# Two-layer GELU MLP using Strassen-Winograd block matrix products

A Trainium2 kernel in Tile, and a series of changes to it. Each change is traced through the code, then its result is given.

The kernel computes GELU(x·w1 + b1)·w2 for 8192 rows, in eight superblocks of 1024 rows. Each unit forms a 2×2-block product from seven smaller ones, `p1` to `p7`. `period(i, j, fill)` interleaves `p1`, `p5`, `p6` and `p2` of the current unit `i` with `p7`, `p3` and `p4` of the previous unit `j`, and calls `fill(1)` to `fill(6)` between them to issue loads, stores and VectorE sums. Nearly all SBUF data are views of one F16 `arena`, whose bytes are reused by offset for weights, transposed x, block sums and results. Inside `tc.manual_schedule()` instructions stand in the order in which the code issues them, and tracked dependencies over overlapping bytes order the engines, so a view is right when its bytes are rewritten only after the last read in that order.

## The inputs

The reference program's inputs, by name, type and shape:

~~~text
x: float32 [16, 512, 768]
w1: float32 [768, 3072]
b1: float32 [3072]
w2: float32 [3072, 768]
~~~

## The kernel

This version passes the check below.

~~~python
from contextlib import ExitStack
import concourse.bass as bass
import concourse.tile as tile
from concourse import bass_utils, mybir
from concourse._compat import with_exitstack
from concourse.masks import make_identity
FP32 = mybir.dt.float32
F16 = mybir.dt.float16
P = 128
ADD = mybir.AluOpType.add
SUB = mybir.AluOpType.subtract
GELU = mybir.ActivationFunctionType.Gelu
PSUM = bass.MemoryType.PSUM
B11, B21, T1, B22, T3, T2, T4 = range(7)
RAW = {B11: (0, 0), T1: (0, 1), B21: (1, 0), B22: (1, 1)}
@with_exitstack
def kernel_body(
    ctx: ExitStack,
    tc: tile.TileContext,
    x: bass.AP,
    w1: bass.AP,
    b1: bass.AP,
    w2: bass.AP,
    out: bass.AP,
):
    nc = tc.nc
    B, M, K = x.shape
    H = w1.shape[1]
    N = w2.shape[1]
    R = B * M
    SB = 1024
    RH = SB // 2
    nsb = R // SB
    KQ = K // P // 2
    NH = H // P // 2
    N2 = N // 2
    NU = RH // P
    xr = x.rearrange("b (s p) k -> p (b s) k", p=P)
    orr = out.rearrange("b (s p) n -> p (b s) n", p=P)
    w1r = w1.rearrange("(kc p) c -> p kc c", p=P)
    w2r = w2.rearrange("(hc s p) n -> p s hc n", s=2, p=P)
    NQ = NH // 2
    N4 = N2 // 2
    FQ = 2 * N4
    wp = ctx.enter_context(tc.tile_pool(name="wp", bufs=1))
    pp = ctx.enter_context(tc.tile_pool(name="pp", bufs=1, space=PSUM))
    dp = ctx.enter_context(tc.tile_pool(name="dp", bufs=1, space=bass.MemoryType.DRAM))
    w1s = [dp.tile([P, 7 * KQ * P], F16, name=f"w1s{n}") for n in range(NH)]
    w2s = {(p, q): dp.tile([P, NQ, N4], F16, name=f"w2s{p}{q}")
           for p in range(1, 8) for q in range(1, 8)}
    ONE = 2
    WB = NQ * N4
    SBUFS = NH * RH
    LB = NQ * 2 * P
    RING = 10
    PAR = 2 * RH * N2 // P
    GR = 4 * NH * RH
    XT_N, XS_N = 4 * KQ * RH, 3 * KQ * RH
    WT_N = 7 * KQ * P
    W2_N = 2 * NH * N4
    GS_N = NH * P
    o_pw = 2 * GR
    o_wt = o_pw + 3 * 1024
    o_tmp = o_wt + 3 * WT_N
    o_x0 = o_tmp + 8 * RH
    o_x1 = o_x0 + W2_N + 2 * GS_N + W2_N
    o_w2 = o_x1 + XT_N + XS_N
    o_ring = o_wt + 2 * WT_N
    o_sum = o_ring + RING * WB
    o_lev = o_sum + 2 * SBUFS
    o_par = o_lev + 8 * LB
    assert XT_N + XS_N <= o_x1 - o_x0 and 2 * GS_N + PAR <= XT_N and W2_N <= XS_N
    assert 2 * XT_N + XS_N + 2 * WT_N + 3 * K <= GR
    arena = wp.tile([P, max(o_w2 + 4 * W2_N, o_par + 4 * PAR)], F16, name="arena")
    def cut(off, n, pattern=None, **dims):
        ap = arena[:, off:off + n]
        return ap.rearrange(pattern, **dims) if pattern else ap
    def halves(off):
        return [cut(off + h * (GR // 2), GR // 2, "p (c a r) -> p c a r", c=NH, a=2)
                for h in range(2)]
    Gs = [halves(0), halves(GR)]
    def g_of(sb):
        return Gs[min(sb, 1)]
    def xt_at(off):
        return cut(off, XT_N, "p (a c r) -> p a c r", a=2, c=2 * KQ)
    def xs_at(off):
        return [cut(off + k * (XS_N // 3), XS_N // 3, "p (c r) -> p c r", c=KQ)
                for k in range(3)]
    XTs = {0: xt_at(o_x0), 1: xt_at(o_x1)}
    XSs = {0: xs_at(o_x0 + XT_N), 1: xs_at(o_x1 + XT_N)}
    for sb in range(2, nsb):
        XTs[sb] = xt_at(sb % 2 * XT_N)
        XSs[sb] = xs_at(2 * XT_N)
    def wt_at(off):
        return cut(off, WT_N)
    def w1_raw(wt):
        return wt[:, 0:4 * KQ * P].rearrange("p (k c) -> p k c", c=2 * P)
    def w1_op(wt, slot):
        raw = wt[:, 0:4 * KQ * P].rearrange("p (a k b c) -> p a b k c", a=2, k=KQ, b=2)
        if slot in RAW:
            return raw[:, RAW[slot][0], RAW[slot][1]]
        return wt[:, slot * KQ * P:(slot + 1) * KQ * P].rearrange("p (k c) -> p k c", c=P)
    o_wt2 = 2 * XT_N + XS_N
    wt_own = [wt_at(o_wt + k * WT_N) for k in range(3)]
    W2P = 2 * W2_N
    o_far = [o_w2 + W2P, o_w2 + W2P + WT_N, o_w2 + W2P + 2 * WT_N, o_w2 + W2P - WT_N]
    slots = dict(enumerate([wt_at(o_wt + k * WT_N) for k in range(3)] + [wt_at(o) for o in o_far]))
    slots.update({7: slots[0], 8: slots[1], 9: slots[2], 10: slots[3], 11: slots[4]})
    wt_late = [wt_at(o_wt2), wt_at(o_wt2 + WT_N)] + wt_own[:2]
    xh_late = [cut(o_wt2 + 2 * WT_N + k * K, K) for k in range(3)]
    pws = [cut(o_pw + k * 1024, 1024).bitcast(FP32) for k in range(3)]
    ring = [cut(o_ring + k * WB, WB, "p (c n) -> p c n", c=NQ) for k in range(RING)]
    GA, GB = [cut(o_sum + k * SBUFS, SBUFS, "p (c r) -> p c r", c=NH) for k in range(2)]
    lev = [[cut(o_lev + (4 * b + k) * LB, LB, "p (c r) -> p c r", c=NQ) for k in range(4)]
           for b in range(2)]
    lev0 = [cut(o_par + PAR + k * LB, LB, "p (c r) -> p c r", c=NQ) for k in range(4)]
    par = [cut(o_par + k * PAR, PAR).bitcast(FP32).rearrange(
        "p (r t h n) -> p r t h n", r=2, t=2, h=2) for k in range(4)]
    def tmp_at(off):
        return cut(off, 4 * RH).bitcast(FP32).rearrange("p (a r) -> p a r", a=2)
    tmps = [tmp_at(o_par + 3 * k * PAR) for k in range(2)]
    tmps0 = [tmp_at(o_lev + 4 * k * RH) for k in range(2)]
    tmps1 = [tmp_at(o_tmp + 4 * k * RH) for k in range(2)]
    o_stage = o_wt + 2 * WT_N
    stage = [cut(o_stage + k * WB, WB, "p (c n) -> p c n", c=NQ)
             for k in range((o_x0 - o_stage) // WB)]
    w2rows = [cut(o_w2 + k * W2P, W2P, "p (c n) -> p c n", c=NH) for k in range(2)]
    w2v = {}
    for k, pair in enumerate(((B11, T3), (B21, B22))):
        for m, slot in enumerate(pair):
            w2v[slot] = w2rows[k][:, :, m * N2:(m + 1) * N2].rearrange("p c (h n) -> p h c n", h=2)
    for slot, off in ((T2, o_x0), (T1, o_x0 + W2_N + 2 * GS_N), (T4, o_x1 + XT_N)):
        w2v[slot] = cut(off, W2_N, "p (h c n) -> p h c n", h=2, c=NH)
    GS = [cut(o, GS_N, "p (c r) -> p c r", c=NH)
          for o in (o_x0 + W2_N, o_x0 + W2_N + GS_N, o_x1, o_x1 + GS_N)]
    osbs = [cut(o, PAR).bitcast(FP32).rearrange("p (a n) -> p a n", a=2)
            for o in (o_wt, o_x1 + 2 * GS_N)]
    par1, par4 = [cut(o, PAR).bitcast(FP32).rearrange("p (r t h n) -> p r t h n", r=2, t=2, h=2)
                  for o in (o_wt, o_x1 + 2 * GS_N)]
    par11 = cut(o_w2, W2P).bitcast(FP32).rearrange("p (c n) -> p c n", c=NH)[:, 0:8, 0:N4].rearrange(
        "p (r t h) n -> p r t h n", r=2, t=2)
    osbs1 = [cut(XT_N + k * PAR, PAR).bitcast(FP32).rearrange("p (a n) -> p a n", a=2)
             for k in range(2)]
    def lev_strip(c, r):
        return [Gs[0][k // 2][:, c:c + NQ, k % 2, r:r + 2 * P] for k in range(4)]
    b1t = wp.tile([P, 2 * NH], FP32, name="b1t")
    ident = wp.tile([P, P], F16, name="ident")
    bX = [pp.tile([P, 512], FP32, name=f"bX{k}") for k in range(2)]
    bY = [pp.tile([P, 512], FP32, name=f"bY{k}") for k in range(2)]
    bZ = pp.tile([P, 512], FP32, name="bZ")
    bW = pp.tile([P, 512], FP32, name="bW")
    bT = [pp.tile([P, 2 * KQ, P], F16, name=f"bT{k}") for k in range(2)]
    with tc.manual_schedule():
        soon, queue, late, slow = [], [], [], []
        def tt(o, a, b, op):
            nc.vector.tensor_tensor(out=o, in0=a, in1=b, op=op)
        def later(n, f, q=None):
            (queue if q is None else q).append((70 + n * 0.52, f))
        def sums(ns):
            for q in (soon, queue):
                while q and ns >= q[0][0] * 0.6:
                    ns -= q[0][0]
                    q.pop(0)[1]()
        def flush(q):
            while q:
                q.pop(0)[1]()
        wts = {}
        def hi_of(n):
            sb, k = divmod(n, NH)
            return k if sb < ONE else k // 2 + NQ * (k % 2)
        def load_wt(n):
            hi = hi_of(n)
            if n >= NH:
                wts[n] = wt_late[n % 4]
                nc.sync.dma_start(out=wts[n], in_=w1s[hi][:])
                return
            wts[n] = slots[n]
            nc.gpsimd.dma_start(out=w1_raw(wts[n]), in_=w1r[:, :, 2 * hi * P:2 * (hi + 1) * P])
        def keep(n):
            nc.sync.dma_start(out=w1s[hi_of(n)][:], in_=wts[n])
        def prep_wt(n):
            o = {s: w1_op(wts[n], s) for s in range(7)}
            for d, a, b in ((T3, B22, T1), (T1, T1, B11), (T2, B22, T1), (T4, B21, T2)):
                later(KQ * P, lambda d=d, a=a, b=b: tt(o[d], o[a], o[b], SUB), soon)
        def load_w2(k, c0, c1):
            nc.gpsimd.dma_start(out=w2rows[k][:, c0:c1, :], in_=w2r[:, k, c0:c1, :])
        W2C = 3
        def prep_w2(d, c, q):
            a, b = {T1: (T3, B11), T2: (B22, T1), T3: (B22, T3), T4: (B21, T2)}[d]
            o = [w2v[s][:, :, c:c + W2C, :] for s in (d, a, b)]
            later(2 * W2C * N4, lambda: tt(*o, SUB), q)
        SLOT = {1: B11, 2: B21, 3: B22, 4: T4, 5: T1, 6: T2, 7: T3}
        staged = [0]
        puts, raws = [], []
        def quarters(p):
            w = w2v[SLOT[p]]
            return w[:, 0, 0:NQ, :], w[:, 1, 0:NQ, :], w[:, 0, NQ:NH, :], w[:, 1, NQ:NH, :]
        def split_w2(p, t=None, q=None):
            b11, b12, b21, b22 = quarters(p)
            def put(q, src):
                nc.sync.dma_start(out=w2s[p, q][:], in_=src)
            if t is None:
                t = {n: stage[(staged[0] + k) % len(stage)] for k, n in enumerate((7, 5, 6, 4))}
                staged[0] += 4
            for n, a, b in ((7, b22, b12), (5, b12, b11), (6, b22, t[5]), (4, b21, t[6])):
                def f(n=n, a=a, b=b):
                    tt(t[n], a, b, SUB)
                    puts.append(lambda: put(n, t[n]))
                later(WB, f, slow if q is None else q)
            return t
        def raw_w2(p):
            b11, _, b21, b22 = quarters(p)
            for n, b in ((1, b11), (2, b21), (3, b22)):
                raws.append(lambda p=p, n=n, b=b: nc.sync.dma_start(out=w2s[p, n][:], in_=b))
        ORDER = (1, 6, 2, 7, 5, 4, 3)
        w2_order = [(ORDER[0], q) for q in (1, 2, 5, 6)]
        for i in range(1, 8):
            for d, q in ((0, 1), (1, 7), (0, 5), (1, 3), (0, 6), (1, 4), (0, 2)):
                if 0 <= i - d < 7:
                    w2_order.append((ORDER[i - d], q))
        w2_at = {pq: n for n, pq in enumerate(w2_order)}
        def ring_of(sb, n):
            return ring[((sb - ONE) * 49 + n) % RING]
        def load_ring(sb, n):
            if n < 49 and sb < nsb:
                nc.sync.dma_start(out=ring_of(sb, n), in_=w2s[w2_order[n]][:])
        xhs = {}
        def xh_of(sb, t):
            if sb < ONE:
                return cut(sb * GR + GR // 2 + t * K, K)
            return xh_late[t % 3]
        def load_x(sb, t):
            xhs[t] = xh_of(sb, t)
            nc.gpsimd.dma_start(out=xhs[t], in_=xr[:, sb * 8 + t, :])
        def xT_of(sb, t):
            return XTs[sb][:, t // NU, :, (t % NU) * P:(t % NU + 1) * P]
        def transpose_dma(sb, t):
            nc.sync.dma_start_transpose(out=xT_of(sb, t), in_=xhs[t])
        def copy_halves(out, in_):
            for c in (slice(0, KQ), slice(KQ, 2 * KQ)):
                nc.scalar.copy(out=out[:, c, :], in_=in_[:, c, :])
        def transpose_pe(sb, t, copy=nc.scalar.copy):
            for kc in range(2 * KQ):
                nc.tensor.transpose(out=bT[t % 2][:, kc, :], in_=xhs[t][:, kc * P:(kc + 1) * P],
                                    identity=ident[:])
            copy(out=xT_of(sb, t), in_=bT[t % 2][:])
        def blocks(sb):
            XT = XTs[sb]
            return [XT[:, a, c:c + KQ, :] for a in range(2) for c in (0, KQ)]
        def x_sums(sb, q, r=slice(0, RH), ks=range(4)):
            A11, A12, A21, A22 = [a[:, :, r] for a in blocks(sb)]
            S1, S2, S4 = [a[:, :, r] for a in XSs[sb]]
            n = KQ * len(range(RH)[r])
            ops = ((S1, A21, A22, ADD), (S2, S1, A11, SUB), (A21, A11, A21, SUB), (S4, A12, S2, SUB))
            for k in ks:
                later(n, lambda k=k: tt(*ops[k]), q)
        def g_sum(k, U, c0=0, c1=NH, q=None):
            G1, G2 = g_of(U // NU)
            r = slice(U % NU * P, (U % NU + 1) * P)
            g11, g21 = G1[:, c0:c1, 0, r], G1[:, c0:c1, 1, r]
            g12, g22 = G2[:, c0:c1, 0, r], G2[:, c0:c1, 1, r]
            s = [t[:, c0:c1, :] for t in GS]
            a, b, op = ((g21, g22, ADD), (s[0], g11, SUB), (g11, g21, SUB), (g12, s[1], SUB))[k]
            later((c1 - c0) * P, lambda: tt(s[k], a, b, op), q)
        G1, G2 = Gs[1]
        OPERAND = {1: G1[:, :, 0, :], 2: G2[:, :, 0, :], 3: GB, 4: G2[:, :, 1, :],
                   5: GA, 6: GB, 7: G1[:, :, 1, :]}
        def half_sums(c, ks=(0, 1, 2)):
            g11, g21, g22 = G1[:, c, 0, :], G1[:, c, 1, :], G2[:, c, 1, :]
            n = len(range(NH)[c]) * RH
            for k in ks:
                o, a, b, op = ((GA[:, c, :], g21, g22, ADD), (GB[:, c, :], GA[:, c, :], g11, SUB),
                               (g21, g11, g21, SUB))[k]
                later(n, lambda o=o, a=a, b=b, op=op: tt(o, a, b, op))
        def s4_sum(r, h):
            c, rr = slice(h * NQ, (h + 1) * NQ), slice(r * 2 * P, (r + 1) * 2 * P)
            later(NQ * 2 * P, lambda: tt(GB[:, c, rr], G2[:, c, 0, rr], GB[:, c, rr], SUB))
        def lev_of(i):
            return lev[(i - 1) % 2] if i else lev0
        def lev_sums(i, c0=0, c1=NQ, ks=(0, 1, 2, 3), q=None, p=None, levs=None):
            A = OPERAND[ORDER[i] if p is None else p]
            a11, a12 = A[:, c0:c1, 0:2 * P], A[:, NQ + c0:NQ + c1, 0:2 * P]
            a21, a22 = A[:, c0:c1, 2 * P:RH], A[:, NQ + c0:NQ + c1, 2 * P:RH]
            s = [t[:, c0:c1, :] for t in (lev_of(i) if levs is None else levs)]
            for k in ks:
                a, b, op = ((a21, a22, ADD), (s[0], a11, SUB), (a11, a21, SUB),
                            (a12, s[1], SUB))[k]
                later((c1 - c0) * 2 * P, lambda k=k, a=a, b=b, op=op: tt(s[k], a, b, op), q)
        class Unit1:
            F = RH
            C = KQ
            def __init__(self, g, sb, k):
                self.g, self.sb, self.k = g, sb, k
                self.hi = hi_of(sb * NH + k)
                self.wt = wts[k if sb < ONE else sb * NH + k]
                self.G = g_of(sb)
                self.XS = XSs[sb]
            def mm(self, p, dst, first, c0, c1):
                A11, A12, A21, A22 = blocks(self.sb)
                a, slot = {1: (A11, B11), 2: (A12, B21), 3: (self.XS[2], B22), 4: (A22, T4),
                           5: (self.XS[0], T1), 6: (self.XS[1], T2), 7: (A21, T3)}[p]
                for c in range(c0, c1):
                    nc.tensor.matmul(out=dst[:, 0:RH], lhsT=w1_op(self.wt, slot)[:, c, :],
                                     rhs=a[:, c, :], start=first and c == 0,
                                     stop=c == self.C - 1, skip_group_check=True)
            def alloc(self):
                self.tmp = (tmps1 if self.sb < ONE else
                            tmps0 if self.sb > ONE and self.k < 4 else tmps)[self.g % 2]
            def c12(self):
                return self.tmp[:, 0, :]
            def c22(self):
                return self.tmp[:, 1, :]
            def right_done(self):
                hi = self.hi
                nc.scalar.activation(out=self.G[1][:, hi, :, :], in_=self.tmp, func=GELU,
                                     bias=b1t[:, 2 * hi + 1:2 * hi + 2])
            def left_done(self, row, bank):
                hi = self.hi
                nc.scalar.activation(out=self.G[0][:, hi, row, :], in_=bank[:, 0:RH], func=GELU,
                                     bias=b1t[:, 2 * hi:2 * hi + 1])
        class Unit2:
            F = N2
            C = NH
            def __init__(self, g, sb, u):
                self.g, self.sb, self.u = g, sb, u
                self.lean = sb > 0
                self.o = (osbs1 if self.lean else osbs)[u % 2]
            def mm(self, p, dst, first, c0, c1):
                if self.lean and p in (1, 2, 4):
                    return
                r = slice(self.u * P, (self.u + 1) * P)
                G1, G2 = g_of(self.sb)
                w = w2v[SLOT[p]]
                for c in range(c0, c1):
                    a = {1: G1[:, c, 0, r], 2: G2[:, c, 0, r], 4: G2[:, c, 1, r],
                         3: GS[3][:, c, :], 5: GS[0][:, c, :], 6: GS[1][:, c, :],
                         7: GS[2][:, c, :]}[p]
                    nc.tensor.matmul(out=dst[:, 0:N2], lhsT=a, rhs=w[:, :, c, :],
                                     start=first and c == 0, stop=c == self.C - 1,
                                     skip_group_check=True)
            def alloc(self):
                pass
            def rows(self, o):
                return o[:, self.u // 2, self.u % 2].rearrange("p h n -> p (h n)")
            def c12(self):
                return self.o[:, 0, N2:N]
            def c22(self):
                return self.o[:, 1, N2:N]
            def right_done(self):
                c0 = N2 if self.lean else 0
                nc.sync.dma_start(out=orr[:, self.sb * 8 + self.u, c0:N], in_=self.o[:, 0, c0:N])
            def left_done(self, row, bank):
                if self.lean and row == 0:
                    return
                if self.lean:
                    tt(self.o[:, 1, 0:N2], bank[:, 0:N2], self.rows(par4), ADD)
                else:
                    nc.scalar.copy(out=self.o[:, row, 0:N2], in_=bank[:, 0:N2])
                if row == 1:
                    nc.sync.dma_start(out=orr[:, self.sb * 8 + NU + self.u, :],
                                      in_=self.o[:, 1, :])
        units3 = {}
        class Unit3:
            F = FQ
            C = 2 * NQ
            def __init__(self, g, sb, i):
                self.g, self.sb, self.i = g, sb, i
                self.p = ORDER[i]
                units3[self.p] = self
                add, dst = {1: (None, 0), 6: (0, 1), 2: (0, 0), 7: (1, 2), 5: (None, 3),
                            3: (1, 1), 4: (2, 0)}[self.p]
                self.add = None if add is None else par[add]
                self.dst = par[dst]
                self.alloc = lambda: None
            def mm(self, q, dst, first, c0, c1, ts=(0, 1)):
                A = OPERAND[self.p]
                s = lev_of(self.i)
                n = w2_at[self.p, q]
                w = ring_of(self.sb, n)
                for c in range(NQ):
                    for t in ts:
                        r = slice(t * P, (t + 1) * P)
                        rr = slice((2 + t) * P, (3 + t) * P)
                        a = {1: A[:, c, r], 2: A[:, NQ + c, r], 4: A[:, NQ + c, rr],
                             3: s[3][:, c, r], 5: s[0][:, c, r], 6: s[1][:, c, r],
                             7: s[2][:, c, r]}[q]
                        nc.tensor.matmul(out=dst[:, t * N4:(t + 1) * N4], lhsT=a,
                                         rhs=w[:, c, :],
                                         start=first and c == 0 and t == ts[0],
                                         stop=c == NQ - 1, skip_group_check=True)
                load_ring(self.sb, n + RING)
            def last(self, banks):
                for t in range(2):
                    self.mm(4, banks[t], True, 0, self.C, (t,))
                    o = self.dst[:, 1, t, 0, :]
                    tt(o, banks[t][:, t * N4:(t + 1) * N4], o, ADD)
                    nc.sync.dma_start(out=orr[:, self.sb * 8 + 2 + t, N2:N2 + N4], in_=o)
            def quarter(self, o, r, h):
                return o[:, r, :, h, :]
            def bank(self, b):
                return b[:, 0:FQ].rearrange("p (t n) -> p t n", t=2)
            def c12(self):
                return self.quarter(self.dst, 0, 1)
            def c22(self):
                return self.quarter(self.dst, 1, 1)
            def right_done(self):
                pass
            def store(self, r):
                bottom, right = {2: (0, 0), 3: (0, 1), 4: (1, 0), 5: (1, 1)}[self.p]
                s0 = self.sb * 8 + bottom * NU + 2 * r
                eng = nc.sync if self.sb + 1 == nsb and self.p != 2 else nc.gpsimd
                eng.dma_start(out=orr[:, s0:s0 + 2, right * N2:(right + 1) * N2],
                              in_=self.dst[:, r].rearrange("p t h n -> p t (h n)"))
            def store_quarter(self, r, h):
                s0 = self.sb * 8 + 2 * r
                c0 = N2 + h * N4
                nc.sync.dma_start(out=orr[:, s0:s0 + 2, c0:c0 + N4], in_=self.dst[:, r, :, h, :])
            @property
            def ends(self):
                return self.sb + 1 == nsb and self.p == ORDER[-1]
            def left_done(self, row, bank):
                o = self.quarter(self.dst, row, 0)
                if self.add is None:
                    nc.scalar.copy(out=o, in_=self.bank(bank))
                else:
                    nc.vector.tensor_tensor(out=o, in0=self.bank(bank),
                                            in1=self.quarter(self.add, row, 0), op=ADD)
                if row == 1:
                    self.finish()
            def finish(self):
                if not self.ends and self.p in (2, 3, 4):
                    self.store(0)
                    self.store(1)
                if self.p == 5:
                    for r in range(2):
                        later(2 * N2, lambda r=r: tt(par[1][:, r], par[1][:, r], par[3][:, r],
                                                     ADD), soon)
            def c22_sum(self, r):
                tt(par[3][:, r], par[2][:, r], par[3][:, r], ADD)
                self.store(r)
        class UnitH(Unit3):
            def __init__(self, g, sb, m):
                self.g, self.sb, self.p = g, sb, HYBRID[m]
                self.lev, self.w = hyb_lev[m], dict(hyb_w[self.p])
                b11, _, b21, b22 = quarters(self.p)
                self.w.update({1: b11, 2: b21, 3: b22})
                self.add = par1 if self.p == 2 else None
                self.dst = {1: par1, 4: par4, 2: par11}[self.p]
                self.alloc = lambda: None
            def mm(self, q, dst, first, c0, c1):
                A, s = OPERAND[self.p], self.lev
                for c in range(NQ):
                    for t in range(2):
                        r = slice(t * P, (t + 1) * P)
                        rr = slice((2 + t) * P, (3 + t) * P)
                        a = {1: A[:, c, r], 2: A[:, NQ + c, r], 4: A[:, NQ + c, rr],
                             3: s[3][:, c, r], 5: s[0][:, c, r], 6: s[1][:, c, r],
                             7: s[2][:, c, r]}[q]
                        nc.tensor.matmul(out=dst[:, t * N4:(t + 1) * N4], lhsT=a,
                                         rhs=self.w[q][:, c, :],
                                         start=first and c == 0 and t == 0,
                                         stop=c == NQ - 1, skip_group_check=True)
            def finish(self):
                if self.p == 2:
                    for n in range(NU):
                        nc.gpsimd.dma_start(
                            out=orr[:, self.sb * 8 + n, 0:N2].rearrange("p (h n) -> p h n", h=2),
                            in_=self.dst[:, n // 2, n % 2])
        HYBRID = (1, 4, 2)
        hyb_lev = [lev_strip(0, 0), lev_strip(NQ, 0), lev_strip(0, 2 * P)]
        hyb_w = {}
        def wb_at(off):
            return cut(off, WB, "p (c n) -> p c n", c=NQ)
        def p1(u, c0, c1):
            u.mm(1, bX[u.g % 2], True, c0, c1)
        def copy_xy(u):
            if isinstance(u, Unit2) and u.lean:
                nc.scalar.copy(out=bY[u.g % 2][:, 0:u.F], in_=u.rows(par1))
                return
            nc.scalar.copy(out=bY[u.g % 2][:, 0:u.F], in_=bX[u.g % 2][:, 0:u.F])
        def add_c22(u):
            w = u.pw[0]
            if isinstance(u, Unit3):
                nc.vector.tensor_tensor(out=u.c22(), in0=u.bank(bY[u.g % 2]), in1=u.bank(w), op=ADD)
            else:
                nc.vector.tensor_tensor(out=u.c22(), in0=bY[u.g % 2][:, 0:u.F],
                                        in1=w[:, 0:u.F], op=ADD)
        def p7(u):
            u.mm(7, bY[u.g % 2], False, 0, u.C)
            add_c22(u)
            if isinstance(u, Unit3) and u.ends:
                u.store_quarter(1, 1)
                u.left_done(1, bY[u.g % 2])
        def p5(u):
            u.mm(5, bW, True, 0, u.C)
            w = pws[u.g % 2]
            nc.scalar.copy(out=w[:, 0:u.F], in_=bW[:, 0:u.F])
            u.pw = [w, w]
            if isinstance(u, Unit3) and u.add is not None:
                u.pw[0] = pws[2]
                nc.vector.tensor_tensor(out=u.bank(u.pw[0]), in0=u.bank(bW),
                                        in1=u.quarter(u.add, 1, 1), op=ADD)
        def p3(u):
            u.mm(3, bZ, False, 0, u.C)
            w = u.pw[1]
            if isinstance(u, Unit3):
                nc.vector.tensor_tensor(out=u.c12(), in0=u.bank(bZ), in1=u.bank(w), op=ADD)
                if u.ends:
                    u.store(0)
            else:
                nc.vector.tensor_tensor(out=u.c12(), in0=bZ[:, 0:u.F], in1=w[:, 0:u.F], op=ADD)
        def p4(u):
            if isinstance(u, Unit3) and u.ends:
                u.last(bX)
                return
            u.mm(4, bY[u.g % 2], False, 0, u.C)
            u.left_done(1, bY[u.g % 2])
        def p6(u):
            u.mm(6, bY[u.g % 2], False, 0, u.C)
            on_act = isinstance(u, Unit3) or (isinstance(u, Unit2) and u.lean) or (isinstance(u, Unit1) and u.sb >= ONE and u.g % 2)
            if isinstance(u, Unit3) and u.add is not None:
                nc.vector.tensor_tensor(out=u.bank(bZ), in0=u.bank(bY[u.g % 2]),
                                        in1=u.quarter(u.add, 0, 1), op=ADD)
            elif on_act:
                nc.scalar.copy(out=bZ[:, 0:u.F], in_=bY[u.g % 2][:, 0:u.F])
            else:
                nc.vector.tensor_copy(out=bZ[:, 0:u.F], in_=bY[u.g % 2][:, 0:u.F])
        def p2(u):
            u.mm(2, bX[u.g % 2], False, 0, u.C)
            u.alloc()
            u.left_done(0, bX[u.g % 2])
        def period(i, j, fill):
            if isinstance(j, Unit1) and isinstance(i, Unit3):
                p1(i, 0, i.C)
                copy_xy(i)
                p7(j)
                fill(1)
                p3(j)
                j.right_done()
                p2(i)
                fill(2)
                p5(i)
                fill(3)
                p4(j)
                fill(4)
                p6(i)
                fill(5)
                fill(6)
                return
            if i:
                p1(i, 0, i.C)
                copy_xy(i)
            lean = isinstance(j, Unit2) and j.lean and isinstance(i, Unit2)
            if lean:
                p5(i)
            if j:
                p7(j)
            fill(1)
            if i and not lean:
                p5(i)
            fill(2)
            if j:
                p3(j)
            fill(3)
            if i:
                p6(i)
            if j:
                j.right_done()
            fill(4)
            if j:
                p4(j)
            fill(5)
            if i:
                p2(i)
            fill(6)
        xf = cut(GR, 8 * K).bitcast(FP32).rearrange("p (t k) -> p t k", t=4)
        wf = cut(GR + 8 * K, 8 * KQ * P).bitcast(FP32).rearrange("p (k c) -> p k c", c=2 * P)
        bf = cut(GR + 8 * K + 8 * KQ * P, 2 * P).bitcast(FP32)[0:2 * NH, :]
        idf = cut(GR + 8 * K + 8 * KQ * P + 2 * P, 2 * P).bitcast(FP32)
        assert 8 * K + 8 * KQ * P + 4 * P <= GR // 2
        for t in range(4):
            nc.sync.dma_start(out=xf[:, t, :], in_=xr[:, t, :])
        wts[0] = slots[0]
        for half in range(2):
            r = slice(half * KQ, (half + 1) * KQ)
            nc.sync.dma_start(out=wf[:, r, :], in_=w1r[:, r, 0:2 * P])
        nc.scalar.dma_start(out=bf, in_=b1.rearrange("(hc p) -> hc p", p=P))
        zero = XTs[1][:, 0]
        nc.vector.memset(zero[:, 0, :], 0.0)
        nc.scalar.activation(out=zero[:, 1, 0:1], in_=zero[:, 0, 0:1], func=GELU)
        make_identity(nc, ident[:])
        make_identity(nc, idf)
        nc.gpsimd.tensor_copy(out=xh_of(0, 4)[:, 0:1], in_=xf[:, 0, 0:1])
        load_wt(1)
        for t in range(4, 8):
            load_x(0, t)
        for n in range(2, 4):
            load_wt(n)
        def spin(n):
            for k in range(n):
                nc.tensor.matmul(out=(bX[1], bY[1])[k % 2][:], lhsT=zero[:, 0, 0:P], rhs=zero[:, 0, :],
                                 start=True, stop=True, skip_group_check=True)
        spin(9)
        for t in range(4):
            xhs[t] = xh_of(0, t)
            nc.vector.tensor_copy(out=xhs[t], in_=xf[:, t, :])
            transpose_pe(0, t, copy_halves if t == 3 else nc.scalar.copy)
            if t == 0:
                nc.tensor.transpose(out=bW[:, 0:2 * NH], in_=bf, identity=idf[0:2 * NH, 0:2 * NH])
                nc.scalar.copy(out=b1t[:], in_=bW[:, 0:2 * NH])
            spin(2)
        for r, c in ((slice(0, KQ), slice(0, P)), (slice(0, KQ), slice(P, 2 * P)),
                     (slice(KQ, 2 * KQ), slice(0, 2 * P))):
            nc.vector.tensor_copy(out=w1_raw(wts[0])[:, r, c], in_=wf[:, r, c])
        banks = {(0, 0): (bX[0], bY[0]), (1, 0): (bX[1], bY[1]),
                 (0, 1): (bW, bZ), (1, 1): (bX[1], bY[1])}
        def plain(n, row, side, half, r=slice(0, RH)):
            slot = ((B11, T1), (B21, B22))[half][side]
            for c in range(KQ):
                nc.tensor.matmul(out=banks[n, row][side][:, r], lhsT=w1_op(wts[n], slot)[:, c, :],
                                 rhs=blocks(0)[2 * row + half][:, c, r],
                                 start=half == 0 and c == 0 and r.start == 0,
                                 stop=half == 1 and c == KQ - 1, skip_group_check=True)
        def plain_done(n, row, side):
            nc.scalar.activation(out=Gs[0][side][:, n, row, :], in_=banks[n, row][side][:, 0:RH],
                                 func=GELU, bias=b1t[:, 2 * n + side:2 * n + side + 1])
        top, bottom = slice(0, 2 * P), slice(2 * P, RH)
        for half in range(2):
            for side in range(2):
                plain(0, 0, side, half)
        for side in range(2):
            plain_done(0, 0, side)
        plain(1, 0, 0, 0)
        transpose_pe(0, 4)
        plain(1, 0, 0, 1)
        plain_done(1, 0, 0)
        transpose_pe(0, 5, nc.vector.tensor_copy)
        plain(1, 0, 1, 0)
        transpose_pe(0, 6)
        plain(1, 0, 1, 1)
        plain_done(1, 0, 1)
        plain(0, 1, 0, 0, top)
        plain(0, 1, 1, 0, top)
        transpose_pe(0, 7, nc.vector.tensor_copy)
        plain(0, 1, 0, 1, top)
        plain(0, 1, 1, 1, top)
        for side in range(2):
            for half in range(2):
                plain(1, 1, side, half, top)
        x_sums(0, soon, top, (0, 1))
        x_sums(0, soon, bottom, (0, 1))
        flush(soon)
        for side in range(2):
            for half in range(2):
                plain(0, 1, side, half, bottom)
            plain_done(0, 1, side)
        plain(1, 1, 0, 0, bottom)
        plain(1, 1, 0, 1, bottom)
        plain_done(1, 1, 0)
        plain(1, 1, 1, 0, bottom)
        prep_wt(2)
        last = [soon.pop()]
        for k in (2, 3):
            for r in (top, bottom):
                x_sums(0, soon, r, (k,))
        flush(soon)
        soon += last
        seq = ([(0, k) for k in range(7)] +
               [(1, 0), (1, 1), (1, 2), (0, 7), (1, 3), (0, 8), (1, 4), (0, 9), (1, 6), (0, 10), (0, 11),
                (1, 5), (1, 10), (1, 11), (1, 7), (1, 8), (1, 9)])
        at = {u: n for n, u in enumerate(seq)}
        over = {7: 0, 8: 1, 9: 2, 10: 3, 11: 4}
        def load_next_x(sb, ts):
            for t in ts:
                load_x(sb, t)
        w2_at_pos = {8: (0, 0, 2), 9: (0, 2, 4), 11: (0, 4, 6), 13: (0, 6, 8),
                     at[1, 6] + 1: (0, 8, 10), at[1, 6] + 2: (0, 10, 12),
                     at[1, 5] + 1: (1, 7, 12), at[1, 10] + 1: (1, 0, 3), at[1, 11] + 1: (1, 3, 7)}
        def loads_a(pos):
            if pos == 0:
                load_wt(4)
                load_next_x(1, (0, 4, 1, 5))
                load_wt(5)
                load_next_x(1, (2, 6, 3, 7))
                load_wt(6)
            for n in range(7, NH):
                if pos == at[1, over[n]] + 1:
                    load_wt(n)
            if pos in w2_at_pos:
                load_w2(*w2_at_pos[pos])
        X1_PE = (3, 7)
        def transposes_a(pos):
            for t in (pos - 1, pos + 3):
                if t not in X1_PE:
                    transpose_dma(1, t)
        def fill_a(pos, slot):
            if pos == 2 and slot == 1:
                plain(1, 1, 1, 1, bottom)
                plain_done(1, 1, 1)
            if pos == at[1, 0] - 2 and slot in (2, 5):
                transpose_pe(1, X1_PE[slot // 3])
            if slot == (1 if pos < at[1, 0] else 4) and pos + 1 < len(seq) and seq[pos + 1][0] == 0:
                prep_wt(seq[pos + 1][1])
            if slot == 4:
                if pos in (3, 6):
                    prep_wt(pos // 6)
                for m, c in ((21, 9), (22, 0), (23, 3), (23, 6)):
                    if pos == m:
                        prep_w2(T2, c, queue)
                        prep_w2(T3, c, late if m == 23 else queue)
                if pos == 23:
                    for c in range(0, NH, W2C):
                        prep_w2(T4, c, late)
            if slot == 1:
                if pos in (at[1, 0] - 2, at[1, 0] - 1):
                    h = pos - at[1, 0] + 2
                    x_sums(1, soon, slice(h * RH // 2, (h + 1) * RH // 2))
                if pos == at[0, NH - 1] + 2:
                    for c in range(0, NH, W2C):
                        prep_w2(T1, c, queue)
                    for k in (0, 1):
                        g_sum(k, 0)
            if pos > at[0, NH - 1]:
                if slot in (1, 4):
                    sums((0, 1100, 0, 0, 1500)[slot])
            elif slot in (1, 2, 4, 5):
                sums((0, 600, 300, 0, 600, 300)[slot])
            if slot == 5:
                loads_a(pos)
                if pos < 5:
                    transposes_a(pos)
                for n in {at[1, 0]: (0, 2, 3, 4, 6, 5), at[1, 1]: (1,)}.get(
                        pos, seq[pos][1:] if pos > at[1, 6] and seq[pos][0] and seq[pos][1] > 6 else ()):
                    keep(n)
            if slot == 6:
                flush(soon)
        def fill_mm1(sb, k, slot):
            n = sb * NH + k
            if sb > ONE and k in (0, 1) and slot == 2:
                units3[5].c22_sum(k)
            if slot == 1:
                if k in (6, 10):
                    lev_sums(0, *((0, 3) if k == 6 else (3, 5)), q=soon)
                elif k >= 3 and k % 2 == 1:
                    m = (k - 3) // 2
                    half_sums(slice(m, m + NQ + 1, NQ), (0, 1, 2) if m < 4 else (0, 1))
                    if k == 9:
                        lev_sums(1, 0, 3)
                        lev_sums(2, 0, 3)
                sums(500)
            if slot == 4:
                sums(1500)
            if slot == 5:
                sums(500)
            if slot == 3 and sb + 1 < nsb:
                if 1 <= k < 9:
                    load_x(sb + 1, k - 1)
                if 3 <= k < 11:
                    transpose_dma(sb + 1, k - 3)
            if slot == 5:
                if k + 3 < NH and n + 3 not in wts:
                    load_wt(n + 3)
                if k >= 3:
                    for m in range(2 * (k - 3), min(2 * (k - 2), RING)):
                        load_ring(sb, m)
            if slot == 6:
                flush(soon)
        def drain(slot):
            while puts:
                puts.pop(0)()
            if slot > 1:
                for f in raws[:2]:
                    f()
                del raws[:2]
        def fill_mm2_one(sb, U, slot):
            if slot == 1:
                flush(queue)
                g_sum(2, U, q=soon)
                if U == 0:
                    g_sum(3, U, q=soon)
                flush(soon)
                if U == 0:
                    for p in (1, 2, 3, 5, 6, 7, 4):
                        raw_w2(p)
                    for p in (5, 6, 7, 3):
                        split_w2(p)
                    hyb_w[1] = split_w2(1)
            drain(slot)
            if slot == 2:
                soon.extend(late)
                late.clear()
                if U + 1 < NU:
                    g_sum(0, U + 1, q=soon)
            if slot == 3 and U > 0:
                g_sum(3, U, q=soon)
            if slot == 4 and U + 1 < NU:
                g_sum(1, U + 1, q=soon)
            if U + 1 == NU and slot == 2:
                lev_sums(None, p=HYBRID[0], levs=hyb_lev[0])
            if slot > 1:
                sums(1200)
            if slow and (U and slot > 1 or slot > 4):
                slow.pop(0)[1]()
                if slow and slot == 6:
                    slow.pop(0)[1]()
            if slot == 6 and U + 1 == NU:
                flush(slow)
                flush(queue)
        def fill_hyb(sb, m, slot):
            drain(slot)
            if m == 0 and slot == 1:
                o = (o_x0 + W2_N, o_x0 + W2_N + WB, o_wt + PAR, o_wt + PAR + WB)
                hyb_w[4] = split_w2(4, dict(zip((5, 6, 7, 4), map(wb_at, o))), queue)
                lev_sums(None, p=HYBRID[1], levs=hyb_lev[1])
            if m == 1 and slot == 1:
                lev_sums(None, p=HYBRID[2], levs=hyb_lev[2])
                o = (o_x1, o_x1 + WB)
                hyb_w[2] = split_w2(2, dict(zip((5, 6, 7, 4), [wb_at(k) for k in o] +
                                                [stage[staged[0] % len(stage)], hyb_w[1][7]])), queue)
            if m == 2 and slot == 2:
                for k in (0, 1):
                    g_sum(k, NU)
            if slot > 0:
                sums(1200)
            if slot == 6:
                flush(queue)
                if m == 2:
                    load_next_x(2, range(3))
        def fill_lean(sb, k, slot):
            U = NU + k
            drain(slot)
            if slot == 1:
                flush(queue)
                g_sum(2, U, q=soon)
                flush(soon)
            if slot == 2 and k + 1 < NU:
                g_sum(0, U + 1, q=soon)
            if slot == 3:
                g_sum(3, U, q=soon)
            if slot == 4 and k + 1 < NU:
                g_sum(1, U + 1, q=soon)
            if slot > 1:
                sums(1200)
            if k == 0 and slot == 6:
                for t in range(3):
                    transpose_dma(2, t)
                load_next_x(2, range(3, 6))
            if k == 1 and slot == 2:
                for n in range(2):
                    load_wt(2 * NH + n)
            if k == 1 and slot == 4:
                for t in range(3, 6):
                    transpose_dma(2, t)
                load_next_x(2, range(6, 8))
            if k == 2 and slot == 4:
                for t in range(6, 8):
                    transpose_dma(2, t)
            if k == 3 and slot == 4:
                x_sums(2, soon)
            if k == 3 and slot == 5:
                for n in (2, 3):
                    load_wt(2 * NH + n)
            if slot == 6 and k == NU - 1:
                flush(soon)
                flush(queue)
                drain(slot)
        def fill_mm2_two(sb, k, slot):
            if k == 0:
                if slot == 1:
                    lev_sums(0, NQ - 1, NQ, (0, 1), soon)
                    flush(soon)
                    lev_sums(0, NQ - 1, NQ, (2, 3), soon)
                    half_sums(slice(NQ - 1, NQ), (0, 1))
                    lev_sums(1, 3, NQ - 1)
                if slot == 6:
                    flush(queue)
                    half_sums(slice(NH - 1, NH), (0, 1))
                    lev_sums(1, NQ - 1, NQ)
                    flush(queue)
                    lev_sums(2, 3, NQ)
                    for m in (NQ - 2, NQ - 1):
                        half_sums(slice(m, m + NQ + 1, NQ), (2,))
            elif slot == 1:
                if k in (2, 3, 4, 5):
                    lev_sums(k + 1)
                if k == 4:
                    s4_sum(1, 1)
                    s4_sum(0, 1)
            if k == 1 and slot == 4:
                s4_sum(1, 0)
                s4_sum(0, 0)
            if k == 1 and slot < 4:
                sums(300)
            elif k > 0 or slot > 1:
                sums(1200)
            if slot == 6 and k > 0:
                flush(queue)
            if k == 6:
                if slot == 1:
                    flush(soon)
                if sb + 1 == nsb and slot in (1, 2):
                    units3[5].c22_sum(slot - 1)
            if sb + 1 < nsb:
                if k in (0, 5, 6) and slot == 6:
                    load_wt((sb + 1) * NH + max(k - 4, 0))
                if k == 6 and slot == 1:
                    x_sums(sb + 1, queue)
        units = [(Unit1, sb, k) for sb, k in seq]
        units += [(Unit2, 0, k) for k in range(NU)]
        units += [(UnitH, 1, m) for m in range(len(HYBRID))]
        units += [(Unit2, 1, k) for k in range(NU)]
        for sb in range(ONE, nsb):
            units += [(Unit1, sb, k) for k in range(NH)]
            units += [(Unit3, sb, k) for k in range(7)]
        prev = None
        for g, (kind, sb, k) in enumerate(units):
            if g < 2:
                loads_a(g)
                if g:
                    transposes_a(g)
                continue
            cur = kind(g, sb, k)
            if g < len(seq):
                period(cur, prev, lambda slot: fill_a(g, slot))
            else:
                f = {Unit1: fill_mm1, Unit2: fill_lean if sb else fill_mm2_one, UnitH: fill_hyb,
                     Unit3: fill_mm2_two}[kind]
                period(cur, prev, lambda slot: f(sb, k, slot))
            prev = cur
        period(None, prev, lambda slot: None)
_INS = ['x', 'w1', 'b1', 'w2']
_OUTS = [((16, 512, 768), 'float32')]
def kernel(**inputs):
    import numpy as _np
    import concourse.bacc as _bacc
    import concourse.tile as _tile
    from concourse import mybir as _mybir
    from concourse.bass_utils import run_bass_kernel_spmd as _run
    nc = _bacc.Bacc("TRN2", target_bir_lowering=False, num_devices=1)
    arrays, args = {}, []
    for name in _INS:
        a = _np.ascontiguousarray(inputs[name])
        if a.dtype.kind in "iu":
            a = a.astype(_np.int64)
        arrays[f"in_{name}_dram"] = a
        args.append(nc.dram_tensor(f"in_{name}_dram", a.shape, _mybir.dt.from_np(a.dtype), kind="ExternalInput").ap())
    for i, (shape, dtype) in enumerate(_OUTS):
        dt = _mybir.dt.from_np(_np.dtype(dtype))
        args.append(nc.dram_tensor(f"out_{i}_dram", shape, dt, kind="ExternalOutput").ap())
    with _tile.TileContext(nc) as tc:
        kernel_body(tc, *args)
    r = _run(nc, [arrays], core_ids=[0])
    got = tuple(r.results[0][f"out_{i}_dram"] for i in range(len(_OUTS)))
    return got[0]
~~~

## The check

Each version is built for the chip and then run in the instruction-level simulator with its race detector on. The run must end, and the outputs must be finite and agree with the reference within bounds. A version can fail by a data race (a PSUM bank conflict among them), a semaphore race, a deadlock, NaN or inf, wrong values, a read of memory that it has not written, or a refusal by the build. The simulator fills memory that was never written with NaN and refuses most reads of bytes that still belong to an earlier tile. Tile gives a tile its slot at its first write; tiles of one tag take their slots in the order in which the code first writes them, while other ready work may be reordered; a deadlock over slots is found when the kernel is built.

## Change 1, to the kernel above

~~~diff
--- before.py
+++ after.py
@@ -107,6 +107,8 @@
     slots = dict(enumerate([wt_at(o_wt + k * WT_N) for k in range(3)] + [wt_at(o) for o in o_far]))
     slots.update({7: slots[0], 8: slots[1], 9: slots[2], 10: slots[3], 11: slots[4]})
     wt_late = [wt_at(o_wt2), wt_at(o_wt2 + WT_N)] + wt_own[:2]
+    wt_far = [wt_at(o_lev + 8 * RH + k * WT_N) for k in range(3)]
+    assert 8 * RH + 3 * WT_N <= 8 * LB
     xh_late = [cut(o_wt2 + 2 * WT_N + k * K, K) for k in range(3)]
     pws = [cut(o_pw + k * 1024, 1024).bitcast(FP32) for k in range(3)]
     ring = [cut(o_ring + k * WB, WB, "p (c n) -> p c n", c=NQ) for k in range(RING)]
@@ -171,7 +173,8 @@
         def load_wt(n):
             hi = hi_of(n)
             if n >= NH:
-                wts[n] = wt_late[n % 4]
+                sb, k = divmod(n, NH)
+                wts[n] = wt_far[k - 4] if 4 <= k < 7 else wt_late[(sb + 2 + k - 7 * (k > 6)) % 4]
                 nc.sync.dma_start(out=wts[n], in_=w1s[hi][:])
                 return
             wts[n] = slots[n]
@@ -758,8 +761,9 @@
                 if 3 <= k < 11:
                     transpose_dma(sb + 1, k - 3)
             if slot == 5:
-                if k + 3 < NH and n + 3 not in wts:
-                    load_wt(n + 3)
+                for m in {0: (3, 4), 1: (5, 6, 7), 2: (8,), 3: (9,), 4: (10,), 8: (11,)}.get(k, ()):
+                    if sb * NH + m not in wts:
+                        load_wt(sb * NH + m)
                 if k >= 3:
                     for m in range(2 * (k - 3), min(2 * (k - 2), RING)):
                         load_ring(sb, m)
~~~

This change puts late weights 4 to 6 in three `wt_far` strips above `tmps0`, rotates the other nine through `wt_late` with an offset by superblock, and loads from a per-unit table. Two things are to be checked: whether each `wt_late` strip's previous unit has issued its last matmul before the reload, and whether the `wt_far` bytes are free of `lev`, `w2rows` and `tmps` data while they hold weights.

Let s be (sb + 2) % 4. Units 0 to 3 take strips s, s+1, s+2, s+3 modulo 4; units 7, 8, 9, 10 and 11 take s, s+1, s+2, s+3 and s. Unit k's last product, `p4(j)`, stands before `fill(5)` of period k + 1. Weights 7 to 10 load in slot 5 of periods 1 to 4, after `p4` of units 0 to 3, and weight 11 in period 8, after `p4` of unit 7. The next superblock's s is one higher, so its weights 0 to 3 take the strips of units 8 to 11. They load in `Unit3` periods 0, 5 and 6 and in the following period 0, when those units are finished.

The two `tmps0` blocks end at `o_lev + 8 * RH`, where `wt_far` begins, and the assert keeps its end below `o_par`, where `tmps` begins. The last readers of `lev`, or of `w2rows` in superblock 2, are `p7(j)` and `p3(j)` of period (sb, 0), ahead of the load in `fill(5)`. `lev` is next written from `k == 9`; unit 6's last product stands in period 7. Each weight stays intact from load to use.

Verdict: it passes the check.

Result: the version passed the check.

## Change 2, to the kernel above

~~~diff
--- before.py
+++ after.py
@@ -712,9 +712,10 @@
                     for c in range(0, NH, W2C):
                         prep_w2(T4, c, late)
             if slot == 1:
-                if pos in (at[1, 0] - 2, at[1, 0] - 1):
-                    h = pos - at[1, 0] + 2
-                    x_sums(1, soon, slice(h * RH // 2, (h + 1) * RH // 2))
+                if pos == at[1, 0] - 2:
+                    x_sums(1, soon, slice(0, RH // 2), (0, 1))
+                if pos == at[1, 0]:
+                    x_sums(1, soon, ks=(2, 3))
                 if pos == at[0, NH - 1] + 2:
                     for c in range(0, NH, W2C):
                         prep_w2(T1, c, queue)
~~~

This change queues operations 0 and 1 of `x_sums(1, ...)` for the first half of the rows before unit (1, 0), and operations 2 and 3 for all rows during its period. Two things are to be checked: whether `S1` and `S2` are written for every row that `p5`, `p6` and the `S4` operation read, and whether the new `A21` and `S4` are complete before `p7` and `p3` read them.

`x_sums` with ks `(0, 1)` writes `S1` and `S2`, and `slice(0, RH // 2)` limits that call to columns 0 to 255. The other call for superblock 1, at position 7, has ks `(2, 3)`: it rewrites `A21` and forms `S4` from `S2` over all 512 columns. The views `XSs[1]` begin at `o_x1 + XT_N`, and columns 256 to 511 of `S1` and `S2` have no writer before unit (1, 0).

In period 7, `fill(1)` queues operations 2 and 3, and `sums(600)` issues the `A21` subtraction. Next stands `p5(i)`: for unit (1, 0) its matmuls take `rhs=a[:, c, :]` from `self.XS[0]`, all 512 columns of `S1`. Half of them were never written, and this is the first such read in issue order. `p6(i)` and the `S4` operation then read the missing half of `S2`.

The new `A21` and `S4` are both issued before `flush(soon)` of slot 6 returns, and `p7` and `p3` of unit (1, 0) stand in period 8. Their order is right, but the read by `p5` has already touched unwritten arena bytes.

Verdict: it reads memory that it has not written, or goes out of bounds.

Result: the version read memory that it had not written, or went out of bounds.

~~~text
RuntimeError: Attempt to read data for sbuf tensor arena_124 (id: 6) accessed memory that's partially uninitialized
~~~

## Change 3, on top of change 1

~~~diff
--- before.py
+++ after.py
@@ -181,10 +181,12 @@
             nc.gpsimd.dma_start(out=w1_raw(wts[n]), in_=w1r[:, :, 2 * hi * P:2 * (hi + 1) * P])
         def keep(n):
             nc.sync.dma_start(out=w1s[hi_of(n)][:], in_=wts[n])
-        def prep_wt(n):
+        def prep_wt(n, ks=()):
             o = {s: w1_op(wts[n], s) for s in range(7)}
-            for d, a, b in ((T3, B22, T1), (T1, T1, B11), (T2, B22, T1), (T4, B21, T2)):
-                later(KQ * P, lambda d=d, a=a, b=b: tt(o[d], o[a], o[b], SUB), soon)
+            early = ((T3, B22, T1, SUB), (T2, T3, B11, ADD), (T4, B21, T2, SUB), (T1, T1, B11, SUB))
+            usual = ((T3, B22, T1, SUB), (T1, T1, B11, SUB), (T2, B22, T1, SUB), (T4, B21, T2, SUB))
+            for d, a, b, op in [early[k] for k in ks] if ks else usual:
+                later(KQ * P, lambda d=d, a=a, b=b, op=op: tt(o[d], o[a], o[b], op), soon)
         def load_w2(k, c0, c1):
             nc.gpsimd.dma_start(out=w2rows[k][:, c0:c1, :], in_=w2r[:, k, c0:c1, :])
         W2C = 3
@@ -397,7 +399,7 @@
                     self.mm(4, banks[t], True, 0, self.C, (t,))
                     o = self.dst[:, 1, t, 0, :]
                     tt(o, banks[t][:, t * N4:(t + 1) * N4], o, ADD)
-                    nc.sync.dma_start(out=orr[:, self.sb * 8 + 2 + t, N2:N2 + N4], in_=o)
+                    (nc.sync, nc.scalar)[t].dma_start(out=orr[:, self.sb * 8 + 2 + t, N2:N2 + N4], in_=o)
             def quarter(self, o, r, h):
                 return o[:, r, :, h, :]
             def bank(self, b):
@@ -628,11 +630,15 @@
             nc.scalar.activation(out=Gs[0][side][:, n, row, :], in_=banks[n, row][side][:, 0:RH],
                                  func=GELU, bias=b1t[:, 2 * n + side:2 * n + side + 1])
         top, bottom = slice(0, 2 * P), slice(2 * P, RH)
+        prep_wt(0, range(3))
+        flush(soon)
         for half in range(2):
             for side in range(2):
                 plain(0, 0, side, half)
         for side in range(2):
             plain_done(0, 0, side)
+        prep_wt(1, range(3))
+        flush(soon)
         plain(1, 0, 0, 0)
         transpose_pe(0, 4)
         plain(1, 0, 0, 1)
@@ -692,6 +698,8 @@
             if pos in w2_at_pos:
                 load_w2(*w2_at_pos[pos])
         X1_PE = (3, 7)
+        X1_AT = ((5, 2), (6, 1))
+        KEEP = {at[1, 0]: range(7), at[0, 7] + 1: (7,), at[0, 8]: (8,), at[0, 9]: (9,), at[0, 10]: (10,), at[0, 11]: (11,)}
         def transposes_a(pos):
             for t in (pos - 1, pos + 3):
                 if t not in X1_PE:
@@ -700,13 +708,15 @@
             if pos == 2 and slot == 1:
                 plain(1, 1, 1, 1, bottom)
                 plain_done(1, 1, 1)
-            if pos == at[1, 0] - 2 and slot in (2, 5):
-                transpose_pe(1, X1_PE[slot // 3])
+            if (pos, slot) in X1_AT:
+                transpose_pe(1, X1_PE[X1_AT.index((pos, slot))])
+            if pos == at[1, 0] - 1 and slot == 2:
+                x_sums(1, soon, slice(RH // 2, RH), (0, 1))
             if slot == (1 if pos < at[1, 0] else 4) and pos + 1 < len(seq) and seq[pos + 1][0] == 0:
                 prep_wt(seq[pos + 1][1])
             if slot == 4:
-                if pos in (3, 6):
-                    prep_wt(pos // 6)
+                if pos in (3, 4):
+                    prep_wt(pos - 3, (3,))
                 for m, c in ((21, 9), (22, 0), (23, 3), (23, 6)):
                     if pos == m:
                         prep_w2(T2, c, queue)
@@ -715,9 +725,10 @@
                     for c in range(0, NH, W2C):
                         prep_w2(T4, c, late)
             if slot == 1:
-                if pos in (at[1, 0] - 2, at[1, 0] - 1):
-                    h = pos - at[1, 0] + 2
-                    x_sums(1, soon, slice(h * RH // 2, (h + 1) * RH // 2))
+                if pos == at[1, 0] - 2:
+                    x_sums(1, soon, slice(0, RH // 2), (0, 1))
+                if pos == at[1, 0]:
+                    x_sums(1, soon, ks=(2, 3))
                 if pos == at[0, NH - 1] + 2:
                     for c in range(0, NH, W2C):
                         prep_w2(T1, c, queue)
@@ -732,8 +743,7 @@
                 loads_a(pos)
                 if pos < 5:
                     transposes_a(pos)
-                for n in {at[1, 0]: (0, 2, 3, 4, 6, 5), at[1, 1]: (1,)}.get(
-                        pos, seq[pos][1:] if pos > at[1, 6] and seq[pos][0] and seq[pos][1] > 6 else ()):
+                for n in KEEP.get(pos, ()):
                     keep(n)
             if slot == 6:
                 flush(soon)
~~~

This change forms `T3`, `T2` and `T4` of weights 0 and 1 early, defers `T1`, splits `x_sums`, moves transposes and `keep` stores to tables, and issues one final store from `nc.scalar`. Two things are to be checked: whether every `plain` read of raw `T1` precedes its in-place subtraction, and whether each `keep(n)` in `KEEP` follows the last write of `wts[n]` and precedes its strip's reuse.

`plain` takes raw `T1` only with side 1 and half 0. Six such calls exist, for weights 0 and 1 with row 0, `top` and `bottom`, and all stand before the unit loop. The one `plain` left at position 2 has half 1 and reads `B22`. `range(3)` selects writes of `T3`, `T2` and `T4`, with `T2` as `T3 + B11`, and leaves `T1` alone. The in-place subtraction `(3,)` is queued at positions 3 and 4, after every raw read.

At position 7 `keep` stores weights 0 to 6. Their last preparation, that of weight 6, is queued at position 5 and flushed there in slot 6; the first reuse of a strip, by weight 7, loads at position 8. Weights 7 to 11 are prepared at positions 9, 11, 13, 15 and 16 and kept at 11, 12, 14, 16 and 17. Their strips receive new data from position 20 on, so each store lies between.

In `x_sums`, the first halves of `S1` and `S2` are queued at position 5 and the second halves at position 6, after `transpose_pe(1, 7)`. `A21` changes only at position 7, so every sum reads original data.

Verdict: it passes the check.

Result: the version passed the check.

## Change 4, on top of change 3

~~~diff
--- before.py
+++ after.py
@@ -725,10 +725,9 @@
                     for c in range(0, NH, W2C):
                         prep_w2(T4, c, late)
             if slot == 1:
-                if pos == at[1, 0] - 2:
-                    x_sums(1, soon, slice(0, RH // 2), (0, 1))
-                if pos == at[1, 0]:
-                    x_sums(1, soon, ks=(2, 3))
+                if pos in (at[1, 0] - 2, at[1, 0] - 1):
+                    h = pos - at[1, 0] + 2
+                    x_sums(1, soon, slice(h * RH // 2, (h + 1) * RH // 2))
                 if pos == at[0, NH - 1] + 2:
                     for c in range(0, NH, W2C):
                         prep_w2(T1, c, queue)
~~~

This change restores the two half-row `x_sums` calls of four operations each, while the call in slot 2 for operations 0 and 1 of the second half stays. Two things are to be checked: whether `transpose_pe` has filled the second-half rows of `XTs[1]` before `x_sums` reads them, and whether `A21` in those rows is unmodified each time `S1` and `S2` are computed from it.

Rows 256 to 511 of `XTs[1]` come from t = 2, 3, 6 and 7. `transposes_a(3)` issues 2 and 6, and `X1_AT` issues `transpose_pe(1, 3)` at position 5 and `transpose_pe(1, 7)` at position 6, slot 1. In `fill_a` that transpose line stands above the `x_sums` lines, so the rows are filled before any sum of them is queued.

At position 6, slot 1, the restored loop has `h` = 1 and queues `S1`, `S2`, `A21 = A11 − A21` and `S4` for these rows. Slot 2 appends `(0, 1)`: `S1` from `A21` and `A22`, then `S2` from `S1` and `A11`. `soon` is emptied from the front, so the appended pair runs behind the in-place `A21`. It leaves `S1` = A11 − A21 + A22 and `S2` = A22 − A21, where A21 + A22 and A21 + A22 − A11 are needed.

`flush(soon)` in slot 6 issues the pair ahead of period 7, where unit (1, 0) starts. `p5` and `p6` of the units of superblock 1 take these sums beside a correct `S4` and `A21`, and half of that superblock's rows get wrong hidden values.

Verdict: it gives wrong values.

Result: the version gave wrong values.

~~~text
output 0 (16, 512, 768): relative error 4.011e-01 (under 2e-2 is asked for); farthest at (3, 321, 486): -12143.6806640625 for -1820.3817138671875
~~~

## Change 5, on top of change 3

~~~diff
--- before.py
+++ after.py
@@ -630,8 +630,6 @@
             nc.scalar.activation(out=Gs[0][side][:, n, row, :], in_=banks[n, row][side][:, 0:RH],
                                  func=GELU, bias=b1t[:, 2 * n + side:2 * n + side + 1])
         top, bottom = slice(0, 2 * P), slice(2 * P, RH)
-        prep_wt(0, range(3))
-        flush(soon)
         for half in range(2):
             for side in range(2):
                 plain(0, 0, side, half)
@@ -715,8 +713,8 @@
             if slot == (1 if pos < at[1, 0] else 4) and pos + 1 < len(seq) and seq[pos + 1][0] == 0:
                 prep_wt(seq[pos + 1][1])
             if slot == 4:
-                if pos in (3, 4):
-                    prep_wt(pos - 3, (3,))
+                if pos in (3, 6):
+                    prep_wt(pos // 6)
                 for m, c in ((21, 9), (22, 0), (23, 3), (23, 6)):
                     if pos == m:
                         prep_w2(T2, c, queue)
~~~

This change removes the early `prep_wt(0, range(3))`, keeps the early one for weight 1, and calls the usual full `prep_wt` for weights 0 and 1 at positions 3 and 6. Two things are to be checked: whether `T1` of `wts[1]` is still raw when its full preparation starts, and whether all seven operands of `wts[0]` and `wts[1]` are final before `keep` stores them and their units read them.

The early `prep_wt(1, range(3))` picks the first three entries of `early`. Their destinations are `T3`, `T2` and `T4`; `T1`, `B11`, `B21` and `B22` are only read. The subtraction `(T1, T1, B11, SUB)` of weight 1 is therefore met once, in the usual list queued at position 6, slot 4. There `T3` is formed again from raw `T1`, then `T1` is reduced, then `T2` and `T4` follow from it. Raw `T1` of either weight is otherwise read by `plain` with side 1 and half 0, and all those calls stand before the unit loop.

For weight 0 the usual list runs at position 3, where `flush(soon)` in slot 6 empties the queue. For weight 1 the same flush acts at position 6. `KEEP` stores both in slot 5 of position 7. Units (0, 0) and (0, 1) are done by `plain` with raw operands, so the first units to read prepared operands are units (1, 0) and (1, 1), at positions 7 and 8. Three raw operands and four written by the list make all seven, each final by then.

Verdict: it passes the check.

Result: the version passed the check.

## Change 6, on top of change 1

~~~diff
--- before.py
+++ after.py
@@ -174,7 +174,7 @@
             hi = hi_of(n)
             if n >= NH:
                 sb, k = divmod(n, NH)
-                wts[n] = wt_far[k - 4] if 4 <= k < 7 else wt_late[(sb + 2 + k - 7 * (k > 6)) % 4]
+                wts[n] = wt_far[k - 4] if 4 <= k < 7 else wt_late[(sb + k - 7 * (k > 6)) % 4]
                 nc.sync.dma_start(out=wts[n], in_=w1s[hi][:])
                 return
             wts[n] = slots[n]
~~~

This change drops the constant 2 from the index into `wt_late`, so each late superblock starts its rotation two strips away from before. Two things are to be checked: whether the strips taken by the loads in `fill_lean` hold no data, such as `par1`, that lean units still read, and whether each reload across a superblock boundary finds its strip released by the previous unit.

For superblock 2 the index of weight 24 is (2 + 0) % 4 = 2 and that of weight 25 is 3. These strips are `wt_own[0]` and `wt_own[1]`, which lie back to back from `o_wt`, 5376 elements for K = 768. `fill_lean` loads both at `k == 1`, slot 2. `par1` is `cut(o_wt, PAR)`, 3072 elements from the same offset. Each lean unit reads its quarter at the start of its period, in `copy_xy`: `in_=u.rows(par1)`. Unit 2 reads elements 1536 to 2303 and unit 3 elements 2304 to 3071, in periods 2 and 3, after both loads were issued.

Those copies therefore put F16 weight pairs, read as fp32, into `bY` in place of the first product. `p7`, `p6` and `p4` build on `bY`, so `c22()`, `c12()` and the lower left block of units (1, 2) and (1, 3) are wrong. Finite F16 halves give finite fp32 words.

Across a superblock boundary, weights 0 to 3 of sb + 1 have indices sb + 1 to sb + 4, those of units 8 to 11, whose products are issued before each load. That rotation is consistent; the damage is to `par1`.

Verdict: it gives wrong values.

Result: the version gave wrong values.

~~~text
output 0 (16, 512, 768): relative error 2.082e-01 (under 2e-2 is asked for); farthest at (3, 398, 404): -99009.359375 for 70.6800765991211
~~~

## Change 7, on top of change 3

~~~diff
--- before.py
+++ after.py
@@ -715,8 +715,8 @@
             if slot == (1 if pos < at[1, 0] else 4) and pos + 1 < len(seq) and seq[pos + 1][0] == 0:
                 prep_wt(seq[pos + 1][1])
             if slot == 4:
-                if pos in (3, 4):
-                    prep_wt(pos - 3, (3,))
+                if pos in (3, 6):
+                    prep_wt(pos // 6)
                 for m, c in ((21, 9), (22, 0), (23, 3), (23, 6)):
                     if pos == m:
                         prep_w2(T2, c, queue)
~~~

This change replaces the deferred `T1`-only steps for weights 0 and 1 with the usual full `prep_wt` at positions 3 and 6, while the early preparations remain. Two things are to be checked: whether the second formation of `T3`, `T2` and `T4` starts from raw operands and gives the same values, and whether `prep_wt(1)` at position 6 completes before `keep(1)` and unit (1, 1) read `wts[1]`.

The early calls with `range(3)` write `T3`, `T2` and `T4` and leave `T1` and the three raw blocks untouched. The usual list then runs once per weight: `T3` from `B22` and raw `T1`, `T1` less `B11`, `T2` as `B22 − T1`, `T4` as `B21 − T2`. With B12 for raw `T1`, that `T2` is B22 − B12 + B11, the same expression as `T3 + B11`, differing only in F16 rounding. `T1` is reduced exactly once. The `plain` calls that read raw `T1`, side 1 and half 0, all precede the unit loop, and the `plain` at position 2 reads `B22`. The early values of `T3`, `T2` and `T4` are overwritten before the first reader outside `prep_wt`.

`prep_wt(1)` enters `soon` at position 6, slot 4, and `flush(soon)` in slot 6 of that position issues whatever remains. `keep(1)` stands at position 7, slot 5, and unit (1, 1) begins at position 8. Weight 8 takes the strip `slots[1]` at position 9, slot 5, after `p4(j)` of unit (1, 1). The strip is complete for both of its readers.

Verdict: it passes the check.

Result: the version passed the check.
